# A change to a kernel

A Trainium2 kernel in raw Bass. Each change is traced through the code before it is run; then its result is given, and at the end why.

## The inputs

From the reference program:

~~~python
D_MODEL = 1024
BATCH = 1
SEQ = 256
DEPTH = 1
CTX_LEN = 256
GRID_W = 64
FOURIER_W = 512
FOURIER_GROUPS = 8
RWKV_W = D_MODEL - FOURIER_W
HEAD = 64
N_HEADS = RWKV_W // HEAD
N_DIR = 2
DECAY_RANK = 64
ICLR_RANK = 64
GATE_RANK = 128
D_FF = 2816
RWKV_PROJ_W = 3 * RWKV_W + N_DIR * DECAY_RANK + N_DIR * ICLR_RANK + GATE_RANK
PROJ_W = FOURIER_W + RWKV_PROJ_W
NORM_EPS = 1e-6
GN_EPS = 64e-5
KK_EPS = 1e-12
N_META = 16
Q_BLOCK = 128
EPS = 1e-6
A_HEADS = 8
A_HEAD_DIM = 64
A_QK_WIDTH = A_HEADS * 2 * A_HEAD_DIM
A_V_WIDTH = A_HEADS * 2 * A_HEAD_DIM
B_HEADS = 8
B_KV_HEADS = 2
B_GROUP = B_HEADS // B_KV_HEADS
B_HEAD_DIM = 128
B_Q_WIDTH = B_HEADS * B_HEAD_DIM
B_KV_WIDTH = B_KV_HEADS * B_HEAD_DIM
ROPE_THETA = 10000.0
SPLITS = (A_QK_WIDTH, A_QK_WIDTH, A_V_WIDTH, B_Q_WIDTH, B_KV_WIDTH, B_KV_WIDTH, D_MODEL, D_MODEL)
IN_WIDTH = sum(SPLITS)
N_EXPERTS = 16
EXPERT_FF = 512
CAPACITY_FACTOR = 2
_drawn_inputs = setup_inputs
def setup_inputs(seed=0):
    out = dict(first_inputs(seed))
    for name, value in second_inputs(seed + 1).items():
        if name != "x":
            out[name + "_2"] = value
    return out
def setup_inputs(seed=0):
    import zlib
    import numpy as np
    out = dict(_drawn_inputs(seed))
    spreads = {}
    factors = {'c_ctx': 2.788,
     'decay_w2': 8.0,
     'iclr_a2': 4.795,
     'k_k': 5.703,
     'k_a': 3.854,
     'gn_g': 5.808,
     'gn_b': 6.207,
     'fourier_g': 3.351,
     'ffn_conv_b': 4.426,
     'g_mix_2': 2.984,
     'lambda_q1_2': 8.0,
     'lambda_k1_2': 2.685,
     'g_subln_2': 4.588,
     'g_qnorm_2': 8.0,
     'g_knorm_2': 8.0,
     'g_ffn_2': 3.752}
    for name, (base, spread) in spreads.items():
        noise = np.random.default_rng([zlib.crc32(name.encode()), seed]).standard_normal(out[name].shape)
        drawn = base * np.exp(spread * noise) if base else spread * noise
        out[name] = jnp.asarray(drawn.astype(out[name].dtype))
    for name, factor in factors.items():
        out[name] = (out[name] * factor).astype(out[name].dtype)
    return out
~~~

## The kernel

This version passes the check below. Parts that the changes do not touch are left out, as marked.

~~~python
from contextlib import ExitStack
import math
import numpy as np
import concourse.bass as bass
from concourse import mybir
ALU = mybir.AluOpType
ACT = mybir.ActivationFunctionType
AX = mybir.AxisListType.X
F32 = mybir.dt.float32
P = 128
D = 1024
KD = D // P
# ... lines 13 to 29 left out
L = META + TX
QC = ((0, 128), (128, 128), (256, 16))
AH = 8
BH = 8
NE = 16
EFF = 512
# ... lines 36 to 42 stand in the diff
    return 384 if b == W_OUT - 1 else 512
def block_rows(b):
    return 6 if b in (W_DOWN + 2, W_DOWN + 5) else 8
def constant_tables():
    t = {}
    i = np.arange(P)
    t["ident"] = np.eye(P)
# ... lines 50 to 56 left out
        before = (a < b) if d == 0 else (a > b)
        after = (a > b) if d == 0 else (a < b)
# ... lines 59 to 75 left out
    tt = np.arange(TX)
# ... lines 77 to 106 left out
def placed(names_and_widths):
    at, out = 0, {}
# ... lines 109 to 128 left out
        self.tensor, self.at, self.end = tensor, start, end
    def take(self, *shape):
        n = int(np.prod(shape))
        v = self.tensor[:, self.at:self.at + n]
        self.at += n
        assert self.at <= self.end, (self.at, self.end)
        if len(shape) == 2:
            return v.rearrange("p (a b) -> p a b", a=shape[0])
        if len(shape) == 3:
            return v.rearrange("p (a b c) -> p a b c", a=shape[0], b=shape[1])
        if len(shape) == 4:
            return v.rearrange("p (a b c d) -> p a b c d", a=shape[0], b=shape[1], c=shape[2])
        return v
# ... lines 142 to 162 left out
def two_blocks(nc, dram, out):
    with ExitStack() as ctx:
        mem = ctx.enter_context(nc.sbuf_tensor("mem", [P, (nc.sbuf_usable_end - nc.sbuf_base) // 64 * 16 - 16], F32))
        ps = ctx.enter_context(nc.psum_tensor("ps", [P, 8, 512], F32))
        sems = {}
        def S(name):
            if name not in sems:
                sems[name] = ctx.enter_context(nc.semaphore(name))
            return sems[name]
        def bank(b):
            return ps[:, b, :]
        total = mem.shape[1]
        whole = Places(mem, 0, total)
        ring_at = whole.at
# ... lines 177 to 179 left out
        mod = whole.take(48, 2)
        coef1 = whole.take(KD, 2)
        coef2 = whole.take(KD)
        cond = whole.take(KD, 2)
        cond_act = whole.take(KD, 2)
# ... lines 185 to 188 left out
        arena = whole.at
# ... lines 190 to 192 left out
        def prm(name, i=0, n=1):
            return params[:, PARAM[name] + i:PARAM[name] + i + n]
        ident = cst("ident")
        m1 = Places(mem, arena, total)
        h = m1.take(KD, TB)
        squares = m1.take(KD, TB)
        r = m1.take(NJ, TX)
        k = m1.take(NJ, TB)
        v = m1.take(NJ, TB)
        kk = m1.take(NJ, TB)
        four = m1.take(NJ, TX)
        cum = m1.take(2, NJ, TB)
        wd = m1.take(TB)
        ad = m1.take(TB)
        gd = m1.take(TX)
        y = m1.take(2, NJ, TX)
# ... lines 209 to 214 stand in the diff
        at_cum = Places(mem, 16384 + arena, total)
        assert at_cum.at == arena + 2 * KD * TB + NJ * TX + 3 * NJ * TB + NJ * TX
        spectrum = at_cum.take(2, NJ, 2 * P)
        mod_rows = at_cum.take(2, 512)
        at_y = Places(mem, at_cum.at + 1024 + 512 + 512 + 256, total)
# ... lines 220 to 222 left out
        ms = Places(mem, ring_at, ring_at + RING * WBLK)
        KB = [ms.take(NJ, 2, C) for _ in range(2)]
        KR = [ms.take(NJ, 2, 2, C) for _ in range(2)]
        RB = [ms.take(NJ, 2, C) for _ in range(2)]
        EC = [ms.take(NJ, C) for _ in range(2)]
        EP = [ms.take(NJ, C) for _ in range(2)]
        EI = [ms.take(NJ, C) for _ in range(2)]
        GM = [ms.take(NJ, 2, 2, C) for _ in range(2)]
        VU = [ms.take(NJ, P) for _ in range(2)]
# ... lines 232 to 237 stand in the diff
        EW = [x.rearrange("p (j c) -> p j c", j=NJ) for x in (wd, ad)]
        mp = Places(mem, arena + 16384, total)
        rw = mp.take(NJ, TX)
        bonus = mp.take(NJ, TX)
        ysq = mp.take(NJ, TX)
# ... lines 243 to 258 left out
        lam4 = Places(mem, m2.at - 2 * L, total).take(4, 64)
        expert_at = m2.at
# ... lines 261 to 304 left out
        for n in range(W_IN):
            last_use[n] = ("mod_rows", n + 1)
        dense = {"proj": (W_IN, W_OUT), "wout": (W_OUT, W_UP), "up": (W_UP, W_DOWN), "proj2": (W_IN2, W_A),
                 "branch_a": (W_A, W_B), "branch_b": (W_B, W_OUT2), "wout2": (W_OUT2, W_END)}
# ... lines 309 to 313 left out
        for n in range(6):
            last_use[W_DOWN + n] = ("down_read", n + 1)
        use = {b: S("ring%d" % (b % RING)) for b in range(RING)}
        def load_block(sp, b, free=True):
            if b >= RING and free:
                sp.wait_ge(S(last_use[b - RING][0]), last_use[b - RING][1])
            n = block_rows(b) * block_columns(b)
            sp.dma_start(ring[b % RING][:, 0:n], dram["weights"][b, :, 0:n]).then_inc(use[b % RING], 16)
# ... lines 322 to 332 left out
        JOBS = {"tiles_made": ("gram0", "gram1", "removalsT", "removals", "keys_turned", "values_turned", "A2",
                               "A2T", "A4", "Q1", "Q2", "inverse8", "M",
                               "MT", "M2", "M2T", "R1", "M4", "R2",
                               "held", "R3", "removed", "state_made"),
                "kept_by_scalar": ("keys_kept", "values_kept", "A2_kept", "A2T_kept", "A4_kept", "inverse8_kept",
                               "M_kept", "MT_kept", "M2_kept", "M2T_kept", "M4_kept", "held_kept",
                               "removed_kept"),
                "kept_by_vector": ("gram0_kept", "gram1_kept", "A_kept", "Q0_kept", "Q1_kept", "Q2_kept",
                               "R1_kept", "R2_kept", "R3_kept")}
# ... lines 342 to 346 left out
        def free_bank(engine, name, n, banks=4):
# ... lines 348 to 354 left out
            else:
                engine.wait_ge(S("proj_taken"), j - 11)
        @block.sync
        def _(sp):
            sp.dma_start(cond, dram["cond"]).then_inc(S("cond_in"), 16)
            sp.dma_start(tokens, dram["tokens"]).then_inc(S("tokens_in"), 16)
# ... lines 361 to 366 stand in the diff
                load_block(sp, b, free=b >= W_OUT + RING)
            for s in range(6):
                if s < 4:
                    b = W_END - RING + (s - W_END % RING) % RING
                    sp.wait_ge(S(last_use[b][0]), last_use[b][1])
                else:
                    sp.wait_ge(S("gffn_norm"), KD)
                sp.dma_start(eslots[s], dram["experts"][s, :, :]).then_inc(S("eslot%d" % s), 16)
            with sp.Fori(1, NE // 2) as i:
                for s in range(6):
                    sp.wait_ge(S(("gate", "up_e", "down_e")[s // 2]), i * (2 if s >= 4 else 1))
                    sp.dma_start(eslots[s], dram["experts"][bass.ds(i * 6 + s, 1), :, :]
                                 .rearrange("o p n -> (o p) n")).then_inc(S("eslot%d" % s), 16)
            sp.wait_ge(S("out_ready"), KD)
            sp.dma_start(out, H[:, :, META:L]).then_inc(S("out_written"), 16)
            sp.wait_ge(S("out_written"), 16)
        @block.tensor
        def _(pe):
            mm = nc.tensor.matmul
            def norm_sums(name, sq, chunks, n, b):
                for c in range(chunks):
                    pe.wait_ge(S("norm_squares"), NORMS[name][1] + c + 1)
                    last = mm(bank(b)[:, 0:n], cst("ones"), sq[:, c, 0:n], start=c == 0, stop=c == chunks - 1)
                last.then_inc(S("norm_sums"), 1)
            def dense_product(name, rhs, n, wait_rhs=None, banks=4, width=None, wait_bank=None):
                b0, b1 = dense[name]
                j = 0
                for b in range(b0, b1):
                    have_block(pe, b)
                    w = block_view(b)
                    for c in range(block_columns(b) // P):
# ... lines 398 to 403 left out
                        for kc in range(KD):
                            if j == 0 and wait_rhs:
                                wait_rhs(kc)
                            last = mm(bank(j % banks)[:, 0:nn], w[:, kc, c * P:(c + 1) * P], rr(kc),
                                      start=kc == 0, stop=kc == KD - 1)
# ... lines 409 to 412 left out
            def turn_mod(n):
                pe.wait_ge(S("mod_rows_kept"), n + 1)
                for c in range(4):
                    i = 4 * n + c
                    last = nc.tensor.transpose(bank(2)[:, 2 * i:2 * i + 2], mod_rows[0:2, n % 2, c * P:(c + 1) * P],
                                               ident[0:2, 0:2])
                last.then_inc(S("mod_turned"), 1)
            pe.wait_ge(S("cond_act"), 1)
            for n in range(W_IN):
                have_block(pe, n)
                if n >= 2:
                    pe.wait_ge(S("mod_rows_kept"), n - 1)
                for kc in range(KD):
                    last = mm(bank(n % 2)[0:2, :], cond_act[:, kc, :], block_view(n)[:, kc, :],
                              start=kc == 0, stop=kc == KD - 1)
                last.then_inc(S("mod_rows"), 1)
                if n >= 1:
                    turn_mod(n - 1)
            turn_mod(W_IN - 1)
            pe.wait_ge(S("mod_kept"), 1)
            dense_product("proj", None, None,
                          wait_rhs=lambda kc: pe.wait_ge(S("h_ready"), 2 * (kc + 1)),
                          width=lambda j: ((TX, lambda kc: h[:, kc, TC:TB]) if j < 8 or j == 18
                                           else (TB, lambda kc: h[:, kc, :])),
# ... lines 437 to 440 left out
            for w, src in ((decay_w, wd), (iclr_w, ad)):
                for d in range(2):
                    for j in range(NJ):
                        if n >= 2:
                            pe.wait_ge(S("lora_taken"), n - 1)
                        mm(bank(4 + n % 2), w[d * 64:d * 64 + 64, j * P:(j + 1) * P], src[d * 64:d * 64 + 64, :],
# ... lines 447 to 449 left out
            for t in range(2):
                for jj in range(2):
# ... lines 452 to 454 left out
                    for q in range(2):
                        j = 2 * jj + q
                        last = mm(bank(6 + n % 2)[:, q * 256:q * 256 + 256], four[:, j, t * P:(t + 1) * P],
# ... lines 458 to 460 left out
            for jj in range(2):
                pe.wait_ge(S("spectrum_kept"), 4)
                for q in range(2):
                    j = 2 * jj + q
                    i = 0
                    for t in range(2):
                        for part, table in ((0, "tok_cos%d"), (1, "tok_sin%d")):
                            last = mm(bank(6 + jj)[:, q * 256:q * 256 + 256], spectrum[:, t, j, part * P:(part + 1) * P],
# ... lines 469 to 471 left out
            for j in range(NJ):
# ... lines 473 to 477 left out
                mm(bank(4), cst("headones"), kk_sq[:, j % 2, :], start=True, stop=True).then_inc(S("kk_sums"), 1)
            pe.wait_ge(S("mixed_kept"), 2)
            norm_sums("four", squares_f, NJ, TX, 6)
            pe.wait_ge(*norm_root("four"))
            pe.wait_ge(S("kk_root"), NJ)
# ... lines 483 to 488 stand in the diff
                flat = lambda x: x.rearrange("p h c -> p (h c)")
                def tiles(name, b, one, *waits):
                    for d in range(2):
                        for w in waits:
                            pe.wait_ge(*turn(w, s, d))
                        for j in range(NJ):
                            last = one(d, j, B(d, b)[:, j * P:(j + 1) * P])
# ... lines 496 to 501 stand in the diff
                            pe.wait_ge(S("keys_staged"), s * 16 + 8 * (d + 1))
                            pe.wait_ge(S("reads_staged"), 2 * at(d))
                            if outputs:
                                pe.wait_ge(S("outs_staged"), 2 * at(d) - 16)
                        for j in (2 * q, 2 * q + 1):
                            last = mm(B(d, q)[:, (j % 2) * 2 * P:(j % 2) * 2 * P + cols], flat(KB[d][:, j, :, :]),
                                      KR[d][:, j, :, :, :].rearrange("p a h c -> p (a h c)")[:, 0:cols],
                                      start=True, stop=True)
# ... lines 510 to 515 stand in the diff
                      "gram0_kept", "gram1_kept")
                tiles("values_turned", 1, lambda d, j, o: nc.tensor.transpose(o[0:64, :], V0[d][:, j, :], ident))
                tiles("A2", 2, product(B1, B2), "A_kept")
                tiles("A2T", 3, product(B2, B1))
                tiles("A4", 0, product(B4, B3), "A2_kept", "A2T_kept", "keys_kept")
                tiles("Q1", 1, product(B3, Q), "values_kept", "Q0_kept")
                tiles("Q2", 2, product(B1, Q), "A4_kept", "Q1_kept")
                tiles("inverse8", 3, lambda d, j, o: nc.tensor.transpose(o, Q[d][:, j, :], ident), "Q2_kept")
                tiles("M", 0, product(B5, B2), "inverse8_kept")
                tiles("MT", 1, product(B2, B5))
                tiles("M2", 2, product(B4, B3), "M_kept", "MT_kept")
                tiles("M2T", 3, product(B3, B4))
                tiles("R1", 0, product(B3, Q))
                tiles("M4", 1, product(B5, B1), "M2_kept", "M2T_kept")
                tiles("R2", 2, product(B1, Q), "R1_kept")
                for d in range(2):
                    for j in range(NJ):
                        for p in range(2):
                            o = B(d, 3)[64 * p:64 * p + 64, j * C:(j + 1) * C]
# ... lines 535 to 541 stand in the diff
                    for j in range(NJ):
                        for p in range(2):
# ... lines 544 to 554 stand in the diff
                                o = B(d, 3)[64 * p:64 * p + 64, j * C:(j + 1) * C]
# ... lines 556 to 568 stand in the diff
                   start=True, stop=True).then_inc(S("bonus_sums"), 1)
            pe.wait_ge(S("y_sum"), 1)
            for j in range(NJ):
                mm(bank(2 + j // 2)[:, (j % 2) * TX:(j % 2 + 1) * TX], cst("headones"), y[:, 0, j, :],
                   start=True, stop=True).then_inc(S("mean_sums"), 1)
            pe.wait_ge(S("gate_in"), 16)
            for j in range(NJ):
                mm(bank(4 + j // 2)[:, (j % 2) * TX:(j % 2 + 1) * TX], gate_w[:, j * P:(j + 1) * P], gd,
                   start=True, stop=True).then_inc(S("gates"), 1)
            pe.wait_ge(S("y_squares"), 1)
            for j in range(NJ):
                mm(bank(6 + j // 2)[:, (j % 2) * TX:(j % 2 + 1) * TX], cst("headones"), ysq[:, j, :],
                   start=True, stop=True).then_inc(S("var_sums"), 1)
            pe.wait_ge(S("rw_ready"), 1)
            dense_product("wout", lambda kc: four[:, kc, :] if kc < NJ else rw[:, kc - NJ, :], TX)
            norm_sums("norm2", sq2, KD, TX, 7)
            pe.wait_ge(S("wout_taken"), KD)
            dense_product("up", lambda kc: h2[:, kc, :], TX,
                          wait_rhs=lambda kc: pe.wait_ge(S("h2_ready"), kc + 1),
                          wait_bank=lambda e, j: e.wait_ge(S("ffn_taps"), 8 * (j + 1)))
            for half in range(2):
                for q in range(3):
                    b = W_DOWN + 3 * half + q
                    have_block(pe, b)
                    for c in range(4):
# ... lines 594 to 596 left out
                        for kc in range(block_rows(b)):
                            last = mm(bank(4 * half + c)[:, 0:TX], block_view(b)[:, kc, c * P:(c + 1) * P],
                                      g[:, 8 * q + kc, :], start=q == 0 and kc == 0,
                                      stop=q == 2 and kc == block_rows(b) - 1)
# ... lines 601 to 606 left out
            dense_product("proj2", lambda kc: u[:, kc, :], L,
                          wait_rhs=lambda kc: pe.wait_ge(S("gmix_norm"), kc + 1))
            pe.wait_ge(S("proj2_taken"), 52)
            n = 0
            for e in range(10):
# ... lines 612 to 614 left out
                for t, (t0, nt) in enumerate(QC):
                    last = nc.tensor.transpose(bank(n % 4)[0:nt, t * P:(t + 1) * P], src[:, t0:t0 + nt], ident)
                last.then_inc(S("V_turned"), 1)
                n += 1
            for e in range(10):
# ... lines 620 to 622 left out
                mm(bank(4)[:, 0:L], cst("ones"), sqq[e % 2], start=True, stop=True).then_inc(S("head_sums"), 1)
            for e in range(10):
# ... lines 625 to 628 left out
                mm(bank(5 + e % 2)[:, 0:L], cst2("rotate"), src, start=True, stop=True).then_inc(S("qk_turned"), 1)
# ... lines 630 to 678 left out
            for e in range(AH):
# ... lines 680 to 682 left out
                mm(bank(4)[:, 0:L], cst("ones"), sqq[e % 2], start=True, stop=True).then_inc(S("head_sums"), 1)
            pe.wait_ge(S("attended_kept"), 16)
            dense_product("branch_a", lambda kc: oa[:, kc, :], L,
                          wait_rhs=lambda kc: pe.wait_ge(S("oa_normed"), kc + 1))
            pe.wait_ge(S("branch_a_taken"), KD)
            dense_product("branch_b", lambda kc: ob[:, kc, :], L, wait_bank=lambda e, j: e.wait_ge(
# ... lines 689 to 776 left out
        def per_channel(cols, n, width):
            return bc(cols.rearrange("p (n o) -> p n o", o=1), P, n, width)
# ... lines 779 to 783 left out
        def _(act):
            A = nc.scalar.activation
            act.dma_start(params, dram["params"]).then_inc(S("params_in"), 16)
            act.dma_start(decay_w, dram["decay_w2"]).then_inc(S("lora_in"), 16)
            act.dma_start(iclr_w, dram["iclr_a2"]).then_inc(S("lora_in"), 16)
            act.dma_start(gate_w, dram["gate_g2"]).then_inc(S("gate_in"), 16)
# ... lines 790 to 797 left out
            A(cond_act, cond, ACT.Silu).then_inc(S("cond_act"), 1)
            act.wait_ge(S("tokens_in"), 16)
            norm("norm1", tokens, squares, KD, TB, 7, root, EPS)
            for n in range(W_IN):
                act.wait_ge(S("mod_rows"), n + 1)
                if n >= 2:
                    act.wait_ge(S("mod_turned"), n - 1)
                A(mod_rows[0:2, n % 2, :], bank(n % 2)[0:2, :], ACT.Copy).then_inc(S("mod_rows_kept"), 1)
            for c in range(KD):
                for half in range(2):
                    act.wait_ge(S("h_scaled"), 2 * c + half + 1)
                    x = h[:, c, half * TC:(half + 1) * TC]
                    A(x, x, ACT.Identity, bias=mod[:, c, 1 - half:2 - half]).then_inc(S("h_ready"), 1)
            for j in range(19):
                act.wait_ge(S("proj"), j + 1)
                b = bank(j % 4)
                if j < 4:
                    A(four[:, j, :], b[:, 0:TX], ACT.Copy).then_inc(S("proj_taken"), 1)
                elif j < 16:
                    dst = r[:, j - 4, :] if j < 8 else k[:, j - 8, :] if j < 12 else v[:, j - 12, :]
                    n = TX if j < 8 else TB
                    A(dst, b[:, 0:n], ACT.Copy, scale=prm("conv", 12 + j - 4)).then_inc(S("conv_mid"), 1)
                elif j == 16:
                    A(wd, b, ACT.Tanh).then_inc(S("proj_taken"), 1)
                elif j == 17:
                    A(ad, b, ACT.Copy).then_inc(S("proj_taken"), 1)
# ... lines 824 to 826 left out
            for dst, base in ((cum_before, "w0"), (iclr, "a0")):
                for d in range(2):
                    for j in range(NJ):
                        act.wait_ge(S("lora"), n + 1)
                        A(dst[:, d, j, :], bank(4 + n % 2), ACT.Sigmoid, bias=prm(base, NJ * d + j))\
                            .then_inc(S("lora_taken"), 1)
                        n += 1
            for n in range(4):
                act.wait_ge(S("spectrum"), n + 1)
                t, jj = n // 2, n % 2
                A(spectrum[:, t, 2 * jj:2 * jj + 2, :], bank(6 + n % 2).rearrange("p (q c) -> p q c", q=2), ACT.Copy)\
                    .then_inc(S("spectrum_kept"), 1)
            for jj in range(2):
                act.wait_ge(S("mixed"), jj + 1)
                A(four[:, 2 * jj:2 * jj + 2, :], bank(6 + jj).rearrange("p (q c) -> p q c", q=2), ACT.Copy)\
# ... lines 842 to 854 left out
            act.wait_ge(S("kk_recip"), NJ)
            norm("four", four, squares_f, NJ, TX, 6, root, EPS, width=FW)
            def steps(s, outputs):
                at = lambda d: 2 * s + d + 1
                for d in range(2):
                    t = token_at(s, d, outputs)
# ... lines 861 to 866 stand in the diff
                        for w in waits:
                            act.wait_ge(*turn(w, s, d))
                        A(dst[d], by_pair(4 * d + b, P), ACT.Copy, scale=scale).then_inc(turns_of(name + "_kept"), 1)
                for d in range(2):
                    act.wait_ge(*turn("keys_turned", s, d))
                    A(KBT[d], by_pair(4 * d, P), ACT.Copy, scale=cst("sign")).then_inc(turns_of("keys_kept"), 1)
                for d in range(2):
                    act.wait_ge(*turn("values_turned", s, d))
                    A(VU[d][0:64, :, :], by_pair(4 * d + 1, P)[0:64, :, :], ACT.Copy).then_inc(turns_of("values_kept"), 1)
# ... lines 876 to 878 left out
                keep("inverse8", 3, B2)
                keep("M", 0, B3)
                keep("MT", 1, B4)
                keep("M2", 2, B1)
                keep("M2T", 3, B5)
                keep("M4", 1, B2)
# ... lines 885 to 890 stand in the diff
                      ps[64:128, 4 * d + 1:4 * d + 3, 0:NJ * C].rearrange("p h (j c) -> p h j c", j=NJ), ACT.Copy).then_inc(turns_of("removed_kept"), 1)
                if outputs:
                    for d in range(2):
# ... lines 894 to 899 stand in the diff
                act.wait_ge(S("keys_staged"), 16 * s + 16)
            act.wait_ge(S("sums_before"), 2)
            with act.Fori(0, 4) as s:
                steps(s, False)
            with act.Fori(4, 8) as s:
# ... lines 905 to 910 left out
            for c in range(KD):
                act.wait_ge(S("h2_scaled"), c + 1)
                A(h2[:, c, :], h2[:, c, :], ACT.Identity, bias=mod[:, 24 + c, 0:1]).then_inc(S("h2_ready"), 1)
# ... lines 914 to 916 left out
            for j in range(2 * NG):
# ... lines 918 to 921 left out
                A(dst, bank(j % 4)[:, 0:TX], ACT.Identity, scale=prm("ffn_conv", 4 * 2 * NG + j),
                  bias=prm("ffn_b", j)).then_inc(S("ffn_mid"), 1)
# ... lines 924 to 928 left out
            for j in range(52):
# ... lines 930 to 933 left out
                A(dst, bank(j % 4)[:, 0:L], ACT.Sigmoid if j >= 36 else ACT.Copy).then_inc(S("proj2_taken"), 1)
# ... lines 935 to 962 left out
            def keep_weights(n):
                un = units[n]
                q0, nq = QC[un.tile]
                for m in range(un.maps):
# ... lines 967 to 974 left out
                    A(buf[0:16, 2, q0:q0 + nq], b[0:16, 2 * P:2 * P + nq], ACT.Copy).then_inc(S("weights_kept"), 1)
            def keep_attended(n):
                un = units[n]
                for m in range(un.maps):
# ... lines 979 to 981 left out
                    A(dst, bank(6 + hd % 2)[:, 0:L], ACT.Copy).then_inc(S("attended_kept"), 1)
# ... lines 983 to 995 left out
            for c in range(KD):
                act.wait_ge(S("u_turned"), c + 1)
                b = bank(1 + c % 2)
                A(utok[:, 0:2, c * P:(c + 1) * P], b[:, 0:2 * P].rearrange("p (t q) -> p t q", t=2), ACT.Copy)
                A(utok[0:16, 2, c * P:(c + 1) * P], b[0:16, 2 * P:3 * P], ACT.Copy).then_inc(S("utok_kept"), 1)
            for i in range(NE // 2):
                act.wait_ge(S("selT"), i + 1)
                act.wait_ge(S("places_turned"), 1)
                A(selT[:, i, :], bank(5 + i % 2)[:, 0:L], ACT.Copy).then_inc(S("selT_kept"), 1)
            def keep_gathered(i):
                for half in range(2):
                    act.wait_ge(S("gathered"), 2 * i + half + 1)
                    A(xsT[:, 4 * half:4 * half + 4, :], bank(half).rearrange("p (c s) -> p c s", c=4), ACT.Copy)\
                        .then_inc(S("xs_kept"), 1)
            def pair(i, more):
# ... lines 1011 to 1016 left out
                A(hidT, bank(2).rearrange("p (f s) -> p f s", f=4), ACT.Copy).then_inc(S("hidT"), 1)
                for half in range(2):
                    act.wait_ge(S("down_e"), 2 * i + half + 1)
                    A(yexp[:, half * 512:(half + 1) * 512], bank(4 + half), ACT.Copy).then_inc(S("y_e"), 1)
                act.wait_ge(S("hid"), i + 1)
            keep_gathered(0)
            with act.Fori(0, NE // 2 - 1) as i:
# ... lines 1024 to 1028 left out
        def _(dve):
            V_ = nc.vector
            tt, stt, ts = V_.tensor_tensor, V_.scalar_tensor_tensor, V_.tensor_scalar
            def apply_norm(name, src, dst, n, rt, rs, gain, done, chunks=KD):
# ... lines 1033 to 1035 left out
                for c in range(chunks):
                    stt(out=dst[:, c, :], in0=src[:, c, :], scalar=gain(c), in1=rs[:, 0:n], op0=ALU.mult,
                        op1=ALU.mult).then_inc(S(done), 1)
            dve.wait_ge(S("params_in"), 16)
            ts(ka_rest, prm("k_a", 0, NJ), -1.0, 1.0, ALU.mult, ALU.add)
            ts(ka_rest2, prm("k_a", 0, NJ), -2.0, 2.0, ALU.mult, ALU.add).then_inc(S("ka_rest"), 1)
# ... lines 1042 to 1054 stand in the diff
                for half in range(2):
                    t = slice(half * TC, (half + 1) * TC)
                    stt(out=h[:, c, t], in0=tokens[:, c, t], scalar=coef1[:, c, 1 - half:2 - half], in1=rstd[:, t],
                        op0=ALU.mult, op1=ALU.mult).then_inc(S("h_scaled"), 1)
            for q in range(12):
# ... lines 1060 to 1064 left out
                stt(out=dst[:, :, 1:TX], in0=src[:, :, 0:TX - 1], scalar=prm("conv", q), in1=dst[:, :, 1:TX],
                    op0=ALU.mult, op1=ALU.add).then_inc(S("conv_steps"), 1)
                dve.wait_ge(S("conv_steps"), 2 * q + 1)
                stt(out=dst[:, :, 0:TX - 1], in0=src[:, :, 1:TX], scalar=prm("conv", 24 + q), in1=dst[:, :, 0:TX - 1],
                    op0=ALU.mult, op1=ALU.add).then_inc(S("conv_steps"), 1)
            dve.wait_ge(S("conv_steps"), 24)
            for j in range(NJ):
                ts(kk[:, j, :], k[:, j, :], prm("k_k", j), None, ALU.mult).then_inc(S("kk_scaled"), 1)
# ... lines 1073 to 1080 left out
            apply_norm("four", four, four, TX, root, rstd, lambda c: prm("fourier_g", c), "four_norm", NJ)
            for d in range(2):
                dve.wait_ge(S("lora_taken"), 16)
                for j in range(NJ):
# ... lines 1085 to 1087 left out
                    last = V_.tensor_tensor_scan(o, keep, x, 0.0, ALU.mult, ALU.add)
# ... lines 1089 to 1096 left out
            def steps(s, outputs):
                at = lambda d: 2 * s + d + 1
                for d in range(2):
                    t = token_at(s, d, outputs)
                    dve.wait_ge(S("decays"), at(d))
# ... lines 1102 to 1104 left out
                    for p in range(2):
                        hp = slice(64 * p, 64 * p + 64)
                        tt(KR[d][hp, :, 0, p, :], kk[hp, :, bass.ds(t, C)], EP[d][hp, :, :], ALU.mult)\
                            .then_inc(S("reads_staged"), 1)
                        if outputs:
                            tt(KR[d][hp, :, 1, p, :], r[hp, :, bass.ds(t - TC, C)], EC[d][hp, :, :], ALU.mult)\
                                .then_inc(S("outs_staged"), 1)
                na = 2 if outputs else 1
# ... lines 1113 to 1119 left out
                for d in range(2):
                    dve.wait_ge(*turn("removalsT", s, d))
                    for dst, name, b in ((B1, "diagT%d", 2), (B5, "offT%d", 2), (B2, "diag%d", 3)):
# ... lines 1123 to 1127 left out
                for d in range(2):
                    dve.wait_ge(*turn("A_kept", s, d))
                    tt(Q[d], B1[d], bc(ident.rearrange("p (o c) -> p o c", o=1), P, NJ, P), ALU.add)\
                        .then_inc(turns_of("Q0_kept"), 1)
                before = "Q0_kept"
                for name, b in (("Q1", 1), ("Q2", 2), ("R1", 0), ("R2", 2), ("R3", 0)):
                    for d in range(2):
                        dve.wait_ge(*turn(name, s, d))
                        dve.wait_ge(*turn(before, s, d))
                        tt(Q[d], by_pair(4 * d + b, P), Q[d], ALU.add).then_inc(turns_of(name + "_kept"), 1)
                    before = name + "_kept"
                for d in range(2):
                    dve.wait_ge(*turn("state_made", s, d))
                    if outputs:
                        dve.wait_ge(S("y_made"), at(d) - 8)
                    tt(ST[d], by_pair(4 * d, P), ST[d], ALU.add).then_inc(S("state_kept"), 1)
                dve.wait_ge(S("state_kept"), 4 * s + 2)
                for d in range(2):
                    tt(ST[d], ST[d], EW[d], ALU.mult).then_inc(S("state_kept"), 1)
                dve.wait_ge(S("state_kept"), 4 * s + 4)
            with dve.Fori(0, 4) as s:
                steps(s, False)
            with dve.Fori(4, 8) as s:
                steps(s, True)
# ... lines 1152 to 1157 stand in the diff
                op1=ALU.add).then_inc(S("y_centred"), 1)
            dve.wait_ge(S("bonus_sums"), NJ)
            n(tt(bonus, four_chunks(0), v[:, :, TC:TB], ALU.mult))
            dve.wait_ge(S("var_root"), 1)
            n(V_.reciprocal(y[:, 1, :, :], y[:, 1, :, :]))
# ... lines 1163 to 1165 left out
            n(tt(y[:, 0, :, :], y[:, 0, :, :], per_channel(prm("gn_g", 0, NJ), NJ, TX), ALU.mult))
            n.wait(dve)
            n(tt(y[:, 0, :, :], y[:, 0, :, :], per_channel(prm("gn_b", 0, NJ), NJ, TX), ALU.add))
            n.wait(dve)
            n(tt(y[:, 0, :, :], y[:, 0, :, :], bonus, ALU.add))
# ... lines 1171 to 1173 left out
            for c in range(KD):
                dve.wait_ge(S("wout"), c + 1)
                stt(out=xres[:, c, :], in0=bank(c % 4)[:, 0:TX], scalar=mod[:, 16 + c, 0:1], in1=xres[:, c, :],
                    op0=ALU.mult, op1=ALU.add).then_inc(S("wout_taken"), 1)
            apply_norm("norm2", xres, h2, TX, root, rstd, lambda c: coef2[:, c:c + 1], "h2_scaled")
            n = Tally(S("ffn_taps"))
            for j in range(2 * NG):
# ... lines 1181 to 1183 left out
                for tap in range(9):
# ... lines 1185 to 1192 left out
                    n(stt(out=o, in0=src[:, r0 + dy:r1 + dy, c0 + dx:c1 + dx],
                          scalar=prm("ffn_conv", tap * 2 * NG + j), in1=o, op0=ALU.mult, op1=ALU.add))
            for c in range(KD):
# ... lines 1196 to 1200 left out
                stt(out=xres[:, c, :], in0=bank(4 * half + q)[:, 0:TX], scalar=mod[:, 40 + c, 0:1], in1=xres[:, c, :],
                    op0=ALU.mult, op1=ALU.add).then_inc(S("down_taken"), 1)
            apply_norm("final1", xres, H[:, :, META:L], TX, root, rstd, lambda c: prm("final_g", c), "H_ready")
            apply_norm("gmix", H, u, L, rt2, rs2, lambda c: prm("g_mix", c), "gmix_norm")
            n = Tally(S("lam_sums"))
            dve.wait_ge(S("lam_in"), 16)
            for q in range(2):
                n(V_.tensor_tensor_reduce(lam4[:, 2 * q, :], lam4[:, 2 * q, :], lam4[:, 2 * q + 1, :], 1.0, 0.0,
                                          ALU.mult, ALU.add, lam_s[:, q:q + 1]))
            ts(sub_gain, prm("subln"), 1.0 - LAM_INIT, None, ALU.mult).then_inc(S("sub_gain"), 1)
# ... lines 1211 to 1226 left out
            for e in range(10):
# ... lines 1228 to 1235 left out
                tt(qk(e), qk(e), sqq[e % 2], ALU.add).then_inc(S("qk_rotated"), 1)
# ... lines 1237 to 1245 left out
            def maxima_and_weights(n):
# ... lines 1247 to 1282 left out
                if old and old.diff:
                    weighed.wait(dve)
                    stt(out=e[0:oq, 0, :], in0=e[0:oq, 1, :], scalar=so[0:oq, 7:8], in1=e[0:oq, 0, :], op0=ALU.mult,
                        op1=ALU.add).then_inc(S("weights"), 1)
# ... lines 1287 to 1300 left out
            for j in range(KD):
                dve.wait_ge(S("wout2"), j + 1)
                tt(H[:, j, :], bank(j % 4)[:, 0:L], H[:, j, :], ALU.add).then_inc(S("wout2_taken"), 1)
# ... lines 1304 to 1371 left out
            def pair(i):
# ... lines 1373 to 1375 left out
                for c in range(KD):
                    dve.wait_ge(S("spread"), i * KD + c + 1)
                    tt(H[:, c, :], bank(6 + c % 2)[:, 0:L], H[:, c, :], ALU.add).then_inc(S("added"), 1)
# ... lines 1379 to 1383 left out
        def _(pool):
# ... lines 1385 to 1393 left out
            def steps(s, outputs):
                at = lambda d: 2 * s + d + 1
                n = Tally(S("keys_staged"), s * 16)
                for d in range(2):
                    t = token_at(s, d, outputs)
                    a = iclr[:, d, :, bass.ds(t, C)]
                    n(tt(T0[d], a, per_channel(prm("k_a", 0, NJ), NJ, C), ALU.mult))
                    n(tt(T1[d], a, kk[:, :, bass.ds(t, C)], ALU.mult))
                    n(G.tensor_copy(V0[d], v[:, :, bass.ds(t, C)]))
                    n.wait(pool)
                    n(tt(T0[d], T0[d], per_channel(ka_rest, NJ, C), ALU.add))
                    n.wait(pool)
                    n(tt(T0[d], T0[d], k[:, :, bass.ds(t, C)], ALU.mult))
                    n.wait(pool)
                    pool.wait_ge(S("decays"), at(d))
# ... lines 1409 to 1415 left out
            with pool.Fori(0, 4) as s:
                steps(s, False)
            with pool.Fori(4, 8) as s:
                steps(s, True)
            pool.wait_ge(S("state_kept"), 4 * 8)
            n = Tally(S("bonus_terms"))
            n(tt(t4, iclr[:, 0, :, TC:TB], iclr[:, 1, :, TC:TB], ALU.add))
            for other, op in ((per_channel(prm("k_a", 0, NJ), NJ, TX), ALU.mult),
                              (per_channel(ka_rest2, NJ, TX), ALU.add), (k[:, :, TC:TB], ALU.mult), (r, ALU.mult),
                              (per_channel(prm("r_k", 0, NJ), NJ, TX), ALU.mult)):
# ... lines 1426 to 1432 left out
            pool.dma_start(H[:, :, 0:META], dram["meta"]).then_inc(S("meta_in"), 16)
            pool.dma_start(late, dram["consts2"]).then_inc(S("consts2_in"), 16)
            pool.dma_start(lam4.rearrange("p a b -> p (a b)"), dram["lambdas"].to_broadcast([P, 256]))\
                .then_inc(S("lam_in"), 16)
            pool.wait_ge(S("branch_a"), 1)
            pool.dma_start(router, dram["router"]).then_inc(S("router_in"), 16)
def blocks_of(w, rows, columns):
    k, n = w.shape
    out = []
    for n0 in range(0, n, columns):
        for k0 in range(0, k, rows * P):
            part = w[k0:k0 + rows * P, n0:n0 + columns]
            r, c = part.shape[0] // P, part.shape[1]
            b = np.zeros((P, WBLK), w.dtype)
            b[:, :r * c] = part.reshape(r, P, c).transpose(1, 0, 2).reshape(P, r * c)
            out.append(b)
    return out
def by_channel(v):
    t, c = v.shape
    return np.ascontiguousarray(v.T.reshape(c // P, P, t).transpose(1, 0, 2))
def laid_out(i):
    i = {k: np.asarray(v) for k, v in i.items()}
    f = np.float32
    vec = lambda v: np.asarray(v).reshape(-1, P).T
    params = {
        "ada_b": i["ada_b"][0], "norm1_g": i["norm1_g"][0], "norm2_g": i["norm2_g"][0], "conv": i["rwkv_conv_w"][0],
        "w0": i["decay_w0"][0], "a0": i["iclr_a0"][0], "k_k": i["k_k"][0], "k_a": i["k_a"][0], "r_k": i["r_k"][0],
# ... lines 1460 to 1466 stand in the diff
    experts = []
    for e in range(0, NE, 2):
        experts += [blocks_of(i[n][0, e + k], r, c)[0] for n, r, c in
                    (("w_gate_2", 8, 512), ("w_up_2", 8, 512), ("w_down_2", 4, 1024)) for k in range(2)]
    table = constant_tables()
    return {
        "consts": np.ascontiguousarray(np.concatenate([table[n] for n in CONST], axis=1).astype(f)),
        "consts2": np.ascontiguousarray(np.concatenate([table[n] for n in CONST2], axis=1).astype(f)),
        "params": np.ascontiguousarray(np.concatenate([vec(params[n]) for n in PARAM], axis=1)),
        "cond": np.ascontiguousarray(np.stack([vec(i["c"][0]), vec(i["c_ctx"])], axis=2)),
# ... lines 1477 to 1482 stand in the diff
        "gate_g2": np.ascontiguousarray(i["gate_g2"][0]),
        "router": np.ascontiguousarray(i["w_router_2"][0].reshape(KD, P, NE).transpose(1, 0, 2)),
        "lambdas": np.concatenate([i[n] for n in ("lambda_q1_2", "lambda_k1_2", "lambda_q2_2", "lambda_k2_2")],
                                  axis=1),
    }
def kernel(**inputs):
# ... lines 1489 to 1492 left out
    dram = {k: nc.dram_tensor(k, v.shape, mybir.dt.from_np(v.dtype), kind="ExternalInput").ap()
            for k, v in arrays.items()}
    out = nc.dram_tensor("out", (P, KD, TX), F32, kind="ExternalOutput").ap()
    two_blocks(nc, dram, out)
    r = run_bass_kernel_spmd(nc, [arrays], core_ids=[0])
    got = r.results[0]["out"]
    return np.ascontiguousarray(got.transpose(2, 1, 0).reshape(1, TX, D))
~~~

## The check

Each version is built for the chip and then run in the instruction-level simulator with its race detector on. The run must end, and the outputs must be finite and agree with the reference within bounds. A version can fail by a data race, a semaphore race, a deadlock, NaN or inf, wrong values, a read of memory that it has not written, or a refusal by the build. The simulator fills memory that was never written with NaN and refuses most reads of bytes that still belong to an earlier tile. The race detector takes semaphore waits and drains, with what follows from them, as order. Queue order serves between TensorE's matmuls and transposes, except in the row-tile case below; on another engine it does not order a compute instruction's write after an earlier compute instruction's read, whatever the distance. It also counts as data races, when nothing orders them, two engines on one PSUM bank and 32-partition quadrant, reads included; two matmuls from different row tiles of one tiling mode into one bank and quadrant; and two Pool instructions in which different Q7 cores both read or both write the same 16 partitions, the cores being counted from each operand's start partition. A wait on an engine's compute instruction covers its earlier compute instructions. Most reads of SBUF or PSUM bytes last written under another tensor's name are refused, padding included.

## Change 1, to the kernel above

~~~diff
--- before.py
+++ after.py
@@ -36,7 +36,8 @@
 CAP = 2 * L // NE
 SLOTS = 64
 LAM_INIT = 0.8 - 0.6
-W_ADA, W_IN, W_OUT, W_UP, W_DOWN, W_IN2, W_A, W_B, W_OUT2, W_END = 0, 12, 17, 19, 30, 36, 49, 51, 53, 55
+W_ADA, W_IN, W_OUT, W_UP, W_DOWN, W_IN2, W_A, W_B, W_OUT2, W_END = 0, 4, 9, 11, 22, 28, 41, 43, 45, 47
+PIECE = 256
 RING = 4
 WBLK = 4096
 def block_columns(b):
@@ -209,6 +210,7 @@
         root = m1.take(TB)
         rstd = m1.take(TB)
         gate_w = m1.take(RW)
+        late_ada = m1.take(KD, PIECE)
         at_h = Places(mem, arena, total)
         cum_before = at_h.take(2, NJ, TB)
         iclr = at_h.take(2, NJ, TB)
@@ -232,6 +234,7 @@
         KBT = [ms.take(NJ, P) for _ in range(2)]
         Q = [ms.take(NJ, P) for _ in range(2)]
         B1, B2, B3, B4, B5 = ([ms.take(NJ, P) for _ in range(2)] for _ in range(5))
+        late_rows = ms.take(2, PIECE)
         spare = [tokens[:, i, 0:TC].rearrange("p (j c) -> p j c", j=NJ) for i in range(KD)]
         V0, X, T0, T1 = spare[0:2], spare[2:4], spare[4:6], spare[6:8]
         ST = [x.rearrange("p (j c) -> p j c", j=NJ) for x in (root, rstd)]
@@ -361,6 +364,12 @@
             sp.dma_start(consts, dram["consts"]).then_inc(S("consts_in"), 16)
             for b in range(0, W_OUT):
                 load_block(sp, b)
+            with sp.Fori(0, 8) as s:
+                for piece in range(2):
+                    sp.wait_ge(S("mod_rows"), 2 * s + (W_IN + piece))
+                    sp.dma_start(late_ada.rearrange("p k c -> p (k c)"),
+                                 dram["late_ada"][bass.ds(2 * s + piece, 1), :, :].rearrange("o p n -> (o p) n"))\
+                        .then_inc(S("late_ada_in"), 16)
             sp.wait_ge(S("state_kept"), 4 * 8)
             sp.wait_ge(S("y_kept"), 2 * 4)
             for b in range(W_OUT, W_END):
@@ -483,6 +492,19 @@
             pe.wait_ge(S("state_zeroed"), 6)
             def B(d, i):
                 return bank(4 * d + i)
+            def late_piece(s, piece):
+                pe.wait_ge(S("late_ada_in"), 32 * s + 16 * (piece + 1))
+                pe.wait_ge(S("mod_rows_kept"), 2 * s + (W_IN + piece))
+                for kc in range(KD):
+                    last = mm(bank(7)[0:2, 256:256 + PIECE], cond_act[:, kc, :], late_ada[:, kc, :],
+                              start=kc == 0, stop=kc == KD - 1)
+                last.then_inc(S("mod_rows"), 1)
+            def turn_piece(s, piece):
+                for c in range(2):
+                    at = 256 + 4 * piece + 2 * c
+                    last = nc.tensor.transpose(bank(3)[:, at:at + 2], late_rows[0:2, piece, c * P:(c + 1) * P],
+                                               ident[0:2, 0:2])
+                last.then_inc(S("mod_turned"), 1)
             def steps(s, outputs):
                 at = lambda d: 2 * s + d + 1
                 cols = 2 * P if outputs else P
@@ -496,6 +518,11 @@
                         last.then_inc(turns_of(name), 1)
                 def product(lhs, rhs):
                     return lambda d, j, o: mm(o, lhs[d][:, j, :], rhs[d][:, j, :], start=True, stop=True)
+                if outputs:
+                    pe.wait_ge(S("y_kept"), at(1) - 10)
+                late_piece(s, 0)
+                pe.wait_ge(S("mod_kept"), s + 1)
+                pe.wait_ge(S("state_kept"), 4 * s)
                 for q in range(2):
                     for d in range(2):
                         if q == 0:
@@ -510,6 +537,7 @@
                         last.then_inc(turns_of("gram%d" % q), 1)
                 tiles("removalsT", 2, lambda d, j, o: mm(o, flat(RB[d][:, j, :, :]), flat(KR[d][:, j, 0, :, :]),
                                                          start=True, stop=True))
+                pe.wait_ge(S("mod_rows_kept"), 2 * s + (W_IN + 1))
                 tiles("removals", 3, lambda d, j, o: mm(o, flat(KR[d][:, j, 0, :, :]), flat(RB[d][:, j, :, :]),
                                                         start=True, stop=True))
                 tiles("keys_turned", 0, lambda d, j, o: nc.tensor.transpose(o, flat(KB[d][:, j, :, :]), ident),
@@ -535,7 +563,9 @@
                             mm(o, KR[d][:, j, 0, p, :], ST[d][:, j, p * C:(p + 1) * C], start=True, stop=False)
                             last = mm(o, GM[d][:, j, 0, p, :], VU[d][:, j, p * C:(p + 1) * C], start=False, stop=True)
                     last.then_inc(turns_of("held"), 1)
-                tiles("R3", 0, product(B2, Q), "M4_kept", "R2_kept")
+                tiles("R3", 0, product(B2, Q), "M4_kept", "R2_kept", "held_kept")
+                turn_piece(s, 0)
+                late_piece(s, 1)
                 for d in range(2):
                     pe.wait_ge(*turn("R3_kept", s, d))
                     pe.wait_ge(*turn("held_kept", s, d))
@@ -544,11 +574,14 @@
                             last = mm(B(d, 1 + p)[64:128, j * C:(j + 1) * C], Q[d][:, j, p * C:(p + 1) * C],
                                       X[d][:, j, :], start=True, stop=True)
                     last.then_inc(turns_of("removed"), 1)
+                pe.wait_ge(S("mod_rows_kept"), 2 * s + (W_IN + 2))
                 for d in range(2):
                     pe.wait_ge(*turn("removed_kept", s, d))
                     for j in range(NJ):
                         last = mm(B(d, 0)[:, j * P:(j + 1) * P], KBT[d][:, j, :], VU[d][:, j, :], start=True, stop=True)
                     last.then_inc(turns_of("state_made"), 1)
+                    if d == 0:
+                        turn_piece(s, 1)
                     if outputs:
                         for j in range(NJ):
                             for p in range(2):
@@ -556,13 +589,13 @@
                                 mm(o, VU[d][:, j, p * C:(p + 1) * C], GM[d][:, j, 1, p, :], start=True, stop=False)
                                 last = mm(o, ST[d][:, j, p * C:(p + 1) * C], KR[d][:, j, 1, p, :], start=False, stop=True)
                         last.then_inc(S("y_made"), 1)
-                pe.wait_ge(S("state_kept"), 4 * s + 4)
-                if outputs:
-                    pe.wait_ge(S("y_kept"), at(1) - 8)
             with pe.Fori(0, 4) as s:
                 steps(s, False)
             with pe.Fori(4, 8) as s:
                 steps(s, True)
+            pe.wait_ge(S("state_kept"), 4 * 8)
+            pe.wait_ge(S("y_kept"), 8)
+            pe.wait_ge(S("mod_kept"), 9)
             for j in range(NJ):
                 pe.wait_ge(S("bonus_terms"), 6)
                 mm(bank(j // 2)[:, (j % 2) * TX:(j % 2 + 1) * TX], cst("headones"), t4[:, j, :],
@@ -861,6 +894,11 @@
                     A(EC[d], cum[:, d, :, bass.ds(t, C)], ACT.Exp, scale=-LOG_DECAY)
                     A(EP[d], cum_before[:, d, :, bass.ds(t, C)], ACT.Exp, scale=-LOG_DECAY)
                     A(EI[d], cum[:, d, :, bass.ds(t, C)], ACT.Exp, scale=LOG_DECAY).then_inc(S("decays"), 1)
+                def keep_piece(piece):
+                    act.wait_ge(S("mod_rows"), 2 * s + (W_IN + piece + 1))
+                    act.wait_ge(S("mod_turned"), 2 * s + W_IN)
+                    A(late_rows[0:2, piece, :], bank(7)[0:2, 256:256 + PIECE], ACT.Copy).then_inc(S("mod_rows_kept"), 1)
+                keep_piece(0)
                 def keep(name, b, dst, *waits, scale=1.0):
                     for d in range(2):
                         act.wait_ge(*turn(name, s, d))
@@ -885,6 +923,7 @@
                 for d in range(2):
                     act.wait_ge(*turn("held", s, d))
                     A(X[d], by_pair(4 * d + 3, C), ACT.Copy).then_inc(turns_of("held_kept"), 1)
+                keep_piece(1)
                 for d in range(2):
                     act.wait_ge(*turn("removed", s, d))
                     A(VU[d][64:128, :, :].rearrange("p j (h c) -> p h j c", h=2),
@@ -894,6 +933,9 @@
                         act.wait_ge(S("y_made"), at(d) - 8)
                         t = s * C - TC if d == 0 else s * -C + (TB - C)
                         A(y[:, d, :, bass.ds(t, C)], by_pair(4 * d + 3, C), ACT.Copy).then_inc(S("y_kept"), 1)
+                act.wait_ge(S("mod_turned"), 2 * s + (W_IN + 2))
+                A(mod[:, bass.ds(4 * s + 16, 4), :], bank(3)[:, 256:264].rearrange("p (n o) -> p n o", o=2), ACT.Copy)\
+                    .then_inc(S("mod_kept"), 1)
                 act.wait_ge(S("reads_staged"), 4 * s + 4)
                 if outputs:
                     act.wait_ge(S("outs_staged"), 4 * s - 12)
@@ -1042,13 +1084,11 @@
             dve.wait_ge(*norm_root("norm1"))
             V_.reciprocal(rstd, root).then_inc(S("norm_recips"), 1)
             dve.wait_ge(S("mod_turned"), W_IN)
-            tt(mod, bank(2)[:, 0:96].rearrange("p (n o) -> p n o", o=2), per_channel(prm("ada_b", 0, 48), 48, 2),
+            tt(mod[:, 0:16, :], bank(2)[:, 0:32].rearrange("p (n o) -> p n o", o=2), per_channel(prm("ada_b", 0, 16), 16, 2),
                ALU.add).then_inc(S("mod_kept"), 1)
             dve.wait_ge(S("mod_kept"), 1)
             stt(out=coef1, in0=mod[:, 8:16, :], scalar=1.0, in1=per_channel(prm("norm1_g", 0, KD), KD, 2),
-                op0=ALU.add, op1=ALU.mult)
-            stt(out=coef2, in0=mod[:, 32:40, 0], scalar=1.0, in1=prm("norm2_g", 0, KD), op0=ALU.add,
-                op1=ALU.mult).then_inc(S("coefs"), 1)
+                op0=ALU.add, op1=ALU.mult).then_inc(S("coefs"), 1)
             dve.wait_ge(S("coefs"), 1)
             dve.wait_ge(S("norm_recips"), 1)
             for c in range(KD):
@@ -1152,6 +1192,12 @@
             n = Tally(S("mix_steps"))
             dve.wait_ge(S("y_kept"), 8)
             tt(y[:, 0, :, :], y[:, 0, :, :], y[:, 1, :, :], ALU.add).then_inc(S("y_sum"), 1)
+            dve.wait_ge(S("mod_kept"), 9)
+            tt(mod[:, 16:48, :], mod[:, 16:48, :], per_channel(prm("ada_b", 16, 32), 32, 2), ALU.add)\
+                .then_inc(S("coefs"), 1)
+            dve.wait_ge(S("coefs"), 2)
+            stt(out=coef2, in0=mod[:, 32:40, 0], scalar=1.0, in1=prm("norm2_g", 0, KD), op0=ALU.add,
+                op1=ALU.mult).then_inc(S("coefs"), 1)
             dve.wait_ge(S("mean_sums"), NJ)
             dve.wait_ge(S("y_sum"), 1)
             stt(out=y[:, 0, :, :], in0=four_chunks(2), scalar=-1.0 / HEAD, in1=y[:, 0, :, :], op0=ALU.mult,
@@ -1460,7 +1506,8 @@
         "gn_g": i["gn_g"][0], "gn_b": i["gn_b"][0], "fourier_g": i["fourier_g"][0], "ffn_conv": i["ffn_conv_w"][0],
         "ffn_b": i["ffn_conv_b"][0], "final_g": i["final_g"], "g_mix": i["g_mix_2"][0], "subln": i["g_subln_2"][0],
         "qnorm": i["g_qnorm_2"][0], "knorm": i["g_knorm_2"][0], "g_ffn": i["g_ffn_2"][0], "g_final": i["g_final_2"]}
-    blocks = (blocks_of(i["ada_w"][0], 8, 512) + blocks_of(i["w_in"][0], 8, 512) + blocks_of(i["w_out"][0], 8, 512)
+    early = W_IN * 512
+    blocks = (blocks_of(i["ada_w"][0][:, :early], 8, 512) + blocks_of(i["w_in"][0], 8, 512) + blocks_of(i["w_out"][0], 8, 512)
               + blocks_of(i["ffn_w_up"][0], 8, 512) + blocks_of(i["ffn_w_down"][0], 8, 512)
               + blocks_of(i["w_in_2"][0], 8, 512) + blocks_of(i["w_branch_a_2"][0], 8, 512)
               + blocks_of(i["w_branch_b_2"][0], 8, 512) + blocks_of(i["w_out_2"][0], 8, 512))
@@ -1477,6 +1524,8 @@
         "tokens": np.concatenate([by_channel(i["ctx"][0]), by_channel(i["x"][0])], axis=2),
         "meta": by_channel(i["meta_tokens_2"]),
         "weights": np.stack(blocks),
+        "late_ada": np.ascontiguousarray(i["ada_w"][0][:, early:].reshape(KD, P, -1, PIECE).transpose(2, 1, 0, 3)
+                                         .reshape(-1, P, KD * PIECE)),
         "experts": np.stack(experts),
         "decay_w2": np.ascontiguousarray(i["decay_w2"][0].reshape(P, RW)),
         "iclr_a2": np.ascontiguousarray(i["iclr_a2"][0].reshape(P, RW)),
~~~

### Trace

1. Hunks in order.
- W_ADA..W_END become 0, 4, 9, 11, 22, 28, 41, 43, 45, 47, and PIECE = 256.
- `late_ada` takes 8 x 256 floats of m1. `late_rows` takes 2 x 256 of ms, inside the ring.
- SP: eight trips of two loads into `late_ada`, on `mod_rows` and `late_ada_in`.
- PE: `late_piece` writes bank 7 [0:2, 256:512]; `turn_piece` writes bank 3 columns 256 to 263. Waits move from trip end to trip start, R3 gains `held_kept`, and three waits follow the loops.
- ACT: `keep_piece` copies bank 7 to `late_rows`; a copy from bank 3 to `mod` increments `mod_kept`.
- DVE: the early add covers 16 chunks. The late add and `coef2` follow `y_sum`.
- Host: `weights` shrinks and `late_ada` is a new input.

2. Block numbers. Every boundary from W_IN on drops by 8, a multiple of RING = 4, so slots do not change: W_OUT 17 and 9 both give slot 1, and W_END 55 and 47 both leave 3. `last_use[n] = ("mod_rows", n + 1)` now serves blocks 0 to 3 with exact values. The host slice `[:, :early]` is 2048 columns, giving 4 blocks. Consistent.

3. Does `late_rows` fit ms? In floats, KB 1024, KR 2048, RB 1024, EC, EP and EI 1536, GM 2048, VU 1024, KBT 1024, Q 1024, B1 to B5 5120: 15872. Adding 512 gives 16384 = RING * WBLK, and `assert self.at <= self.end` accepts equality. m1 grows by 8 KiB, from 25344 to 27392 floats past `arena`. The arena offset is in lines left out, so that total cannot be formed.

4. Who else uses those bytes? `late_rows` lies in ring slot 3. Block 7 there is read by PE in the projection; ACT's first write waits for `mod_rows` 5, which PE raises after that work. After the loop SP refills only past `state_kept` 32. That rests on `state_made` of trip 7, d = 1, which follows the last `turn_piece`, so the reload is ordered. `late_ada` lies past `gate_w`. The printed overlay `at_y` starts at arena + 21760, which is y; its contents are left out. Both views belong to tensor `mem`, so no name changes.

5. Loads. SP waits `2 * s + (W_IN + piece)`: s=0 gives 4, 5; s=3 gives 10, 11; s=7 gives 18, 19. PE raises `mod_rows` to 5 after piece (0,0), 6 after (0,1), up to 20. Each load therefore follows the previous piece's matmuls. PE waits `32 * s + 16 * (piece + 1)`: 16, 32, ..., 256. Only one load is in flight, so no other increment can fill a count. The host array is (16, 128, 2048), and the view `(o p) n` gives 128 by 2048.

6. Bank 7 at trip start. Previous users are ACT's copy of the preceding piece and, in output trips, its copy of y. `mod_rows_kept >= 2 * s + (W_IN + piece)` is 4 at s=0 and 18 at s=7, so earlier pieces are out. `y_kept >= at(1) - 10` is 2s - 8: 0 at s=4, 2 at s=5, 6 at s=7, exactly the preceding trip's copies. At s=0 the mixing copy from bank 7 is covered by `pe.wait_ge(S("mixed_kept"), 2)`. Could removals (d=1) then collide with `keep_piece(0)`? The inserted wait for 2s + 5 stands before removals.

7. Second piece. Held leaves data in columns 0 to 255 of banks 3 and 7 for ACT. R3 now waits `held_kept` for each d, so after R3 both reads are done before `turn_piece(s, 0)` enters bank 3 and `late_piece(s, 1)` enters bank 7. R3 itself uses banks 0 and 4, which DVE reads. The `removed` matmuls go to banks 1, 2, 5 and 6. The wait for 2s + 6 before `state_made` puts ACT's second read of bank 7 ahead of `y_made` d=1.

8. Do columns 256 to 259 of bank 3 survive? Between the two turns nothing else writes bank 3. `turn_piece(s, 1)` then adds 260 to 263, and `y_made` writes only columns 0 to 255. Its start flag clears bits over the bank, but the Trainium skill's PSUM page says bits are cleared, not data. No accumulation group is open across a transpose: each y pair is start then stop, after the turn.

9. ACT reads bank 3 at trip end. In output trips it first copies y for both directions, so PE has left bank 3. In other trips PE goes on to bank 4 and then bank 7. Next-trip products wait `mod_kept >= s + 1`: DVE supplies 1, ACT adds one per trip, so trip 1 needs 2 and trip 7 needs 8. Bank 3 is protected.

10. Can DVE's own wait for `mod_kept` 1 be met by ACT? ACT's first increment needs `mod_turned` 6, which PE reaches only after waiting `mod_kept` 1. Ordered. `mod_turned` is 4 early plus two per trip; ACT's guard of 2s + 4 before either row write means both turns of the preceding trip are done.

11. Moved waits. The old end wait 4s + 4 for `state_kept` is now 4s at the next start, before the grams reuse banks 0 and 4. Only `late_piece` comes ahead of it, and that touches bank 7. After the loops `state_kept` 32, `y_kept` 8 and `mod_kept` 9 cover the bonus and mean banks.

12. Deadlock? ACT increments `decays` before `keep_piece(0)`, and PE's first piece needs only SP and the preceding trip. ACT produces `held_kept` before `keep_piece(1)`; PE needs it for R3 and then emits piece 1; ACT goes on to removed. PE's `turn_piece(s, 1)` needs `removed_kept` for d=0, which ACT gives before waiting 2s + 6. No cycle.

13. Operands and values. `late_rows[0:2, ...]` with the 2 by 2 identity has the shape `turn_mod` uses: partition 0 start, [128, 2] fp32 output. Chunk 16 + 4s + 2 piece + c matches column 256 + 4 piece + 2c; the last trip fills 44 to 47. DVE waits `mod_kept` 9, adds `ada_b` 16 to 47, waits `coefs` 2, then forms `coef2`. No printed line waits `coefs` 3, so is the norm2 read ordered? The tally waits `n.wait(dve)` lie between, on later DVE instructions, and a wait covers earlier ones. ACT's bias reads follow `h2_scaled`. `coef1` carries `coefs` 1 itself.

14. Nothing found fails. The remaining doubt is the unformed m1 total and hidden overlays. The riskiest new access is the pair of turns into bank 3, closed by `held_kept` on R3 and `mod_kept` at trip start. The forecast is a pass.

Verdict before the run: it passes the check (chance of passing: 84 in 100).

### Result

The version passed the check.

## Why change 1 passed

A near version failed with a data race:

~~~text
PsumBankConflict: PSUM bank conflict (core 0): PE WRITE(ps) and the earlier Activation READ(ps) both use PSUM bank 7, partitions 0-31, and nothing orders them: the earlier instruction is Activation instruction #95 and engine PE is only synchronized with Activation instructions through #94.
Prior Instruction I-4091 : ACT Activation wait:S[mod_turned]>=R[Activation_tmp_4088] out=[dt.float32@mem_set+15872:[[53200, 2], [1, 256]]] in=[dt.float32@ps_set+3840:[[4096, 2], [1, 256]], 0, 1, 0] func=ActivationFunctionType.Copy  update:S[mod_rows_kept]++1
[cut]
~~~

From that version to this one:

~~~diff
--- before.py
+++ after.py
@@ -519,9 +519,9 @@
                 def product(lhs, rhs):
                     return lambda d, j, o: mm(o, lhs[d][:, j, :], rhs[d][:, j, :], start=True, stop=True)
+                if outputs:
+                    pe.wait_ge(S("y_kept"), at(1) - 10)
                 late_piece(s, 0)
                 pe.wait_ge(S("mod_kept"), s + 1)
                 pe.wait_ge(S("state_kept"), 4 * s)
-                if outputs:
-                    pe.wait_ge(S("y_kept"), at(1) - 10)
                 for q in range(2):
                     for d in range(2):
@@ -538,4 +538,5 @@
                 tiles("removalsT", 2, lambda d, j, o: mm(o, flat(RB[d][:, j, :, :]), flat(KR[d][:, j, 0, :, :]),
                                                          start=True, stop=True))
+                pe.wait_ge(S("mod_rows_kept"), 2 * s + (W_IN + 1))
                 tiles("removals", 3, lambda d, j, o: mm(o, flat(KR[d][:, j, 0, :, :]), flat(RB[d][:, j, :, :]),
                                                         start=True, stop=True))
@@ -563,6 +564,5 @@
                             last = mm(o, GM[d][:, j, 0, p, :], VU[d][:, j, p * C:(p + 1) * C], start=False, stop=True)
                     last.then_inc(turns_of("held"), 1)
-                pe.wait_ge(S("mod_rows_kept"), 2 * s + (W_IN + 1))
-                tiles("R3", 0, product(B2, Q), "M4_kept", "R2_kept")
+                tiles("R3", 0, product(B2, Q), "M4_kept", "R2_kept", "held_kept")
                 turn_piece(s, 0)
                 late_piece(s, 1)
@@ -581,4 +581,6 @@
                         last = mm(B(d, 0)[:, j * P:(j + 1) * P], KBT[d][:, j, :], VU[d][:, j, :], start=True, stop=True)
                     last.then_inc(turns_of("state_made"), 1)
+                    if d == 0:
+                        turn_piece(s, 1)
                     if outputs:
                         for j in range(NJ):
@@ -588,5 +590,4 @@
                                 last = mm(o, ST[d][:, j, p * C:(p + 1) * C], KR[d][:, j, 1, p, :], start=False, stop=True)
                         last.then_inc(S("y_made"), 1)
-                turn_piece(s, 1)
             with pe.Fori(0, 4) as s:
                 steps(s, False)
~~~

The tightest place is bank 7 early in a trip. `late_piece(s, 0)` writes `bank(7)[0:2, 256:256 + PIECE]`, ACT's `keep_piece(0)` reads it, and soon `tiles("removals", 3, ...)` writes bank 7 for d=1, since `B(1, 3)` is bank 7. The columns do not help: the check counts two engines on one bank and quadrant.

What orders them is `pe.wait_ge(S("mod_rows_kept"), 2 * s + (W_IN + 1))` directly before removals. In the near version that wait stood only after the `held` matmuls. Its message names an Activation read at `ps_set+3840`, which is 7 * 512 + 256, into `mem_set+15872`, where `late_rows` piece 0 starts, with `mod_rows_kept` incremented. The PE instruction is cut off; it is likely removals d=1, because the writes between the piece and removals go to banks 0, 1, 4, 5, 2, 6 and 3.

The rule is the PSUM bank rule of the check and message; the Trainium skill's PSUM page gives the same collision on the chip.

Other differing lines close further pairs, not run: `"held_kept"` on R3 (ACT's held read of bank 3), the earlier `y_kept` wait (ACT's y read of bank 7), and `turn_piece(s, 1)` moved to d=0 (ACT's y read of bank 3).

The trace in hindsight. The forecast was right. Step 6 decided it: it asked whether removals (d=1) could collide with `keep_piece(0)` and closed that with the wait for 2s + 5, the line whose late placement failed in the near version. Steps 7 and 9 close other bank 3 and bank 7 pairs.

The 15872 floats of step 3 agree with the message's `mem_set+15872`, and the waits recount: `mod_rows` to 20, `late_ada_in` to 256, `mod_kept` to 9.

Steps 3 and 14 left the m1 total open, and step 4 the contents of `at_y`, all on lines left out. The pass settles for this check that the build had room and that no overlay broke the run.

To carry over. When a new matmul borrows unused columns of a PSUM bank inside a pipelined loop, list every later write to that bank and quadrant by the matmul engine, and check that the wait on the other engine's read stands before the first of them that the read does not itself wait for.
